# A change to a kernel

A Trainium2 kernel in Tile. Each change is traced through the code before it is run; then its result is given, and at the end why.

## The inputs

From the reference program:

~~~python
D_MODEL = 1024
BATCH = 1
SEQ = 256
DEPTH = 2
CHUNK = 64
N_A = DEPTH // 2
N_B = DEPTH - N_A
N_DENSE = (DEPTH + 1) // 2
N_MOE = DEPTH // 2
GMLP_CHUNK = 128
A_FFN = 6 * D_MODEL
A_HALF = A_FFN // 2
A_GROUPS = 8
A_GROUP_DIM = A_HALF // A_GROUPS
B_HEAD_DIM = 64
B_HEADS = D_MODEL // B_HEAD_DIM
Q_BLOCK = 128
D_FF = ((8 * D_MODEL // 3 + 255) // 256) * 256
N_EXPERTS = 8
TOP_K = 2
D_EXPERT = 7 * D_MODEL // 2
RMS_EPS = 1e-6
NEG_INF = -1e30
kernel_name = "yoco_gmlp_fox_moe_trunk"
_drawn_inputs = setup_inputs
def setup_inputs(seed: int = 0) -> dict:
    key = jax.random.key(seed)
    ks = jax.random.split(key, 24)
    def dense(k, shape, fan_in, s=1.0):
        return jax.random.normal(k, shape, jnp.float32) * (s * fan_in ** -0.5)
    def gain(k, shape):
        return 1.0 + 0.02 * jax.random.normal(k, shape, jnp.float32)
    return {
        "x": jax.random.normal(ks[0], (BATCH, SEQ, D_MODEL), jnp.float32),
        "a_norm_g": gain(ks[1], (N_A, D_MODEL)),
        "a_w_in": dense(ks[2], (N_A, D_MODEL, A_FFN), D_MODEL),
        "a_v_norm_g": gain(ks[3], (N_A, A_HALF)),
        "a_w_spatial": dense(ks[4], (N_A, A_GROUPS, GMLP_CHUNK, GMLP_CHUNK), GMLP_CHUNK, 0.5),
        "a_b_spatial": 1.0 + 0.1 * jax.random.normal(ks[5], (N_A, A_GROUPS, GMLP_CHUNK), jnp.float32),
        "a_w_out": dense(ks[6], (N_A, A_HALF, D_MODEL), A_HALF),
        "f_norm_g": gain(ks[7], (N_DENSE, D_MODEL)),
        "f_w_in": dense(ks[8], (N_DENSE, D_MODEL, 2 * D_FF), D_MODEL),
        "f_w_out": dense(ks[9], (N_DENSE, D_FF, D_MODEL), D_FF),
        "kv_norm_g": gain(ks[10], (D_MODEL,)),
        "kv_w": dense(ks[11], (D_MODEL, 2 * D_MODEL + B_HEADS), D_MODEL),
        "kv_b_f": 4.0 + 0.1 * jax.random.normal(ks[12], (B_HEADS,), jnp.float32),
        "k_norm_g": gain(ks[13], (B_HEAD_DIM,)),
        "b_norm_g": gain(ks[14], (N_B, D_MODEL)),
        "b_w_in": dense(ks[15], (N_B, D_MODEL, 2 * D_MODEL), D_MODEL),
        "q_norm_g": gain(ks[16], (N_B, B_HEAD_DIM)),
        "b_w_out": dense(ks[17], (N_B, D_MODEL, D_MODEL), D_MODEL),
        "m_norm_g": gain(ks[18], (N_MOE, D_MODEL)),
        "m_w_router": dense(ks[19], (N_MOE, D_MODEL, N_EXPERTS), D_MODEL),
        "m_w_in": dense(ks[20], (N_MOE, N_EXPERTS, D_MODEL, 2 * D_EXPERT), D_MODEL),
        "m_w_out": dense(ks[21], (N_MOE, N_EXPERTS, D_EXPERT, D_MODEL), D_EXPERT),
    }
def setup_inputs(seed=0):
    import zlib
    import numpy as np
    out = dict(_drawn_inputs(seed))
    spreads = {}
    factors = {'a_v_norm_g': 3.438,
     'kv_norm_g': 8.0,
     'kv_b_f': 3.807,
     'k_norm_g': 5.066,
     'b_norm_g': 4.507,
     'q_norm_g': 8.0,
     'm_norm_g': 2.68}
    for name, (base, spread) in spreads.items():
        noise = np.random.default_rng([zlib.crc32(name.encode()), seed]).standard_normal(out[name].shape)
        drawn = base * np.exp(spread * noise) if base else spread * noise
        out[name] = __import__('jax').numpy.asarray(drawn.astype(out[name].dtype))
    for name, factor in factors.items():
        out[name] = (out[name] * factor).astype(out[name].dtype)
    return out
~~~

## The kernel

This version passes the check below. Parts that the changes do not touch are left out, as marked.

~~~python
from contextlib import ExitStack
import numpy as np
import concourse.bacc as bacc
import concourse.bass as bass
import concourse.tile as tile
from concourse import mybir
from concourse._compat import with_exitstack
from concourse.bass_utils import run_bass_kernel_spmd
from concourse.masks import make_identity
F32 = mybir.dt.float32
F32R = mybir.dt.float32r
BF16 = mybir.dt.bfloat16
I32 = mybir.dt.int32
U32 = mybir.dt.uint32
AF = mybir.ActivationFunctionType
ALU = mybir.AluOpType
AX = mybir.AxisListType
P = 128
D = 1024
KT = D // P
T = 256
TT = T // P
A_HALF = 3072
GD = 384
NG = 8
D_FF = 2816
NF = D_FF // 256
NH = 16
HD = 64
NE = 8
D_EXP = 3584
NJ = D_EXP // 256
EPS = 1e-6
FAR = 1e30
HE = HD + 2
BIG = TT * NH * HE
UNIT = 2048
HALF = 1024
N_BIG = 14
N_PARTS = 6
MAGIC = float(0x5F3759DF)
class Stream:
    def __init__(self, nc, big, parts_pool, units, depth):
        self.nc, self.big, self.pool, self.units = nc, big, parts_pool, units
        self.raw, self.parts = [], []
        self.low = nc.vector
        self.next = self.col = 0
        self.set_depth(depth)
    def set_depth(self, depth):
        self.depth = depth
        self.fill()
    def fill(self):
        while len(self.raw) < self.depth and self.next < len(self.units):
            u = self.units[self.next]
            self.next += 1
            if callable(u):
                u()
                continue
            f = u.shape[1]
            t = self.big.tile([P, BIG], F32, name="w_raw", tag="big")
            self.nc.sync.dma_start(t[:, :f], u)
            self.raw.append((t, f))
    def split(self):
        rest = self.split_high()
        return bool(rest and rest())
    def split_high(self):
        if not self.raw:
            return None
        t, f = self.raw[0]
        n = f if f <= HALF else f // 2
        src = t[:, self.col : self.col + n]
        hi = self.pool.tile([P, HALF], F32R, name="w_hi", tag="hi")
        lo = self.pool.tile([P, HALF], F32R, name="w_lo", tag="lo")
        self.nc.scalar.copy(hi[:, :n], src)
        self.parts.append((hi[:, :n], lo[:, :n]))
        self.col += n
        done = self.col == f
        if done:
            self.raw.pop(0)
            self.col = 0
        def rest(low=None, fill=True):
            (low or self.low).tensor_sub(lo[:, :n], src, hi[:, :n].bitcast(F32))
            if done and fill:
                self.fill()
            return True
        return rest
    def ahead(self, held=0, limit=N_PARTS):
        while len(self.parts) < min(N_PARTS - held, limit) and self.split():
            pass
    def take(self, held=0, limit=N_PARTS):
        self.ahead(held + 1 if self.parts else held, limit)
        return self.parts.pop(0)
    def take_one(self):
        if not self.parts:
            self.split()
        return self.parts.pop(0)
def phase(nc, pool, size):
    nc.gpsimd.memset(pool.tile([P, size // 4], F32, name="phase"), 0.0)
@with_exitstack
def trunk(ctx: ExitStack, tc: tile.TileContext, a, out):
    nc = tc.nc
    ctx.enter_context(tc.manual_schedule())
    PS = bass.MemoryType.PSUM
    const = ctx.enter_context(tc.tile_pool(name="const", bufs=1))
    bigp = ctx.enter_context(tc.tile_pool(name="bigp", bufs=N_BIG))
    parts_pool = ctx.enter_context(tc.tile_pool(name="parts", bufs=N_PARTS))
    gains = ctx.enter_context(tc.tile_pool(name="gains", bufs=1))
    small = ctx.enter_context(tc.tile_pool(name="small", bufs=2))
    pads = ctx.enter_context(tc.tile_pool(name="pads", bufs=1))
    phase(nc, pads, 64)
    xnp = ctx.enter_context(tc.tile_pool(name="xnp", bufs=4))
    ps_mm = ctx.enter_context(tc.tile_pool(name="psmm", bufs=2, space=PS))
    ps_aux = ctx.enter_context(tc.tile_pool(name="psaux", bufs=2, space=PS))
    ps_acc = ctx.enter_context(tc.tile_pool(name="psacc", bufs=4, space=PS))
    def mm_bank():
        return ps_mm.tile([P, 512], F32, name="mm", tag="mm")
    def aux_bank():
        return ps_aux.tile([P, 512], F32, name="aux", tag="aux")
    def acc_bank():
        return ps_acc.tile([P, 512], F32, name="acc", tag="acc")
    def big(dt, name):
        return bigp.tile([P, BIG], dt, name=name, tag="big")
    def bigT(dt, name):
        return big(dt, name)[:, :UNIT].rearrange("p (k n) -> p k n", k=KT)
    def bigN(dt, name):
        return big(dt, name)[:, :UNIT].rearrange("p (t d) -> p t d", t=TT)
    def tok(t):
        return slice(t * P, (t + 1) * P)
    def mm3(o, x, w, start, stop):
        nc.tensor.matmul(o, x[0], w[0], start=start, stop=False)
        nc.tensor.matmul(o, x[0], w[1], start=False, stop=False)
        nc.tensor.matmul(o, x[1], w[0], start=False, stop=stop)
    side = []
    def pop_side(n=1):
        for _ in range(n):
            if side:
                side.pop(0)()
    gain = {}
    def gain_tile():
        return gains.tile([P, D], F32, name="gain", tag="gain")
    def load_gain(name, eng=nc.sync):
        g = gain_tile()
        eng.dma_start(g, a[name].partition_broadcast(P))
        gain[name] = g
    h = const.tile([P, TT, D], F32, name="h")
    g_a = const.tile([P, KT], F32, name="g_a")
# ... lines 147 to 151 left out
    pa = ga.enter_context(tc.tile_pool(name="pa", bufs=1))
    pb = ga.enter_context(tc.tile_pool(name="pb", bufs=2))
    def load_group(g):
        def go():
            gvs[g] = pb.tile([P, GD], F32, name="gv", tag="gv", bufs=1)
            nc.sync.dma_start(gvs[g], a["a_gv"][g * GD : (g + 1) * GD].partition_broadcast(P))
            wsps[g] = pb.tile([P, P], F32, name="wsp", tag="wsp", bufs=1)
            nc.sync.dma_start(wsps[g], a["a_sp"][g])
        return go
# ... lines 161 to 184 left out
    def moe_units(dense_first):
        r = []
        for s in range(NE * NJ):
            e, j = divmod(s, NJ)
            r += [a["m_in"][e, j, 0], a["m_in"][e, j, 1]]
            if dense_first and s == 2:
                r += [a["m_out"][0, 0]]
            if s > (1 if dense_first else 0):
                r += [a["m_out"][(s - 1) // NJ, (s - 1) % NJ]]
        last = a["m_out"][NE - 1, NJ - 1]
        r += [last[:, :HALF], last[:, HALF:]]
        return r
    units += moe_units(True)
    ws = Stream(nc, bigp, parts_pool, units, 6)
    iota_e = const.tile([P, NE], F32, name="iota_e")
    number = const.tile([P, TT], F32, name="number")
    ssh = const.tile([P, TT], F32, name="ssh")
    spare = const.tile([P, 1], F32, name="spare")
    ident = const.tile([P, P], F32, name="ident")
    make_identity(nc, ident)
    wr = const.tile([P, KT * NE], F32, name="wr")
    wr2 = const.tile([P, KT, 2 * NE], F32R, name="wr2")
    iota_1 = const.tile([P, T], F32, name="iota_1")
    for t, pattern, base, step in (
        (iota_e, [[1, NE]], 0, 0), (iota_1, [[1, T]], 1, 0), (number, [[P, TT]], 1, 1)
    ):
        nc.gpsimd.iota(t, pattern, base=base, channel_multiplier=step, allow_small_or_imprecise_dtypes=True)
    strict = const.tile([P, P], BF16, name="strict")
    ones = const.tile([P, P], BF16, name="ones")
    nc.gpsimd.memset(strict, 1.0)
    nc.gpsimd.memset(ones, 1.0)
    nc.gpsimd.affine_select(strict, strict, [[1, P]], ALU.is_gt, 0.0, base=0, channel_multiplier=-1)
    def router_weights():
        nc.gpsimd.dma_start(wr, a["wr"])
        wr3 = wr.rearrange("p (k n) -> p k n", k=KT)
        nc.scalar.copy(wr2[:, :, :NE], wr3)
        nc.vector.tensor_sub(wr2[:, :, NE:], wr3, wr2[:, :, :NE].bitcast(F32))
    def rsqrt(y, ss, scale, steps=False):
        n = ss.shape[1]
        v = small.tile([P, n], F32, name="rs_v", tag=f"v{n}")
        t = small.tile([P, n], F32, name="rs_t", tag=f"t{n}")
        todo = [
            lambda: nc.vector.tensor_scalar(v, ss, scale, EPS, ALU.mult, ALU.add),
            lambda: nc.vector.tensor_scalar(y.bitcast(I32), v.bitcast(I32), -0.5, MAGIC, ALU.mult, ALU.add),
            lambda: nc.vector.tensor_scalar(v, v, -0.5, None, op0=ALU.mult),
        ]
        def square_(c):
            nc.vector.scalar_tensor_tensor(t[:, c], y[:, c], v[:, c], y[:, c], ALU.mult, ALU.mult)
        def newton(c):
            nc.vector.scalar_tensor_tensor(y[:, c], t[:, c], 1.5, y[:, c], ALU.add, ALU.mult)
        for _ in range(3):
# ... lines 236 to 248 left out
    def square(t, room=None):
        sq = xn_tile() if room is None else room
        nc.scalar.activation(sq, h[:, t, :], AF.Square, accum_out=ssh[:, t : t + 1])
    def times_gain(xn, t, b, g):
        cs = slice(b * 512, (b + 1) * 512)
        nc.vector.tensor_mul(xn[:, cs], h[:, t, cs], g[:, cs])
    def xn_tile():
        return xnp.tile([P, D], F32, name="xn", tag="xn")
    def normed(t, r, g):
        xn = xn_tile()
        nc.vector.scalar_tensor_tensor(xn, h[:, t, :], r[:, t : t + 1], g, ALU.mult, ALU.mult)
        return xn
    def to_T_half(xn, t, x, b):
        pt = aux_bank().rearrange("p (k n) -> p k n", k=4)
        for k in range(4):
            nc.tensor.transpose(pt[:, k], xn[:, (4 * b + k) * P : (4 * b + k + 1) * P], ident)
        oh = x[0][:, 4 * b : 4 * b + 4, tok(t)]
        ol = x[1][:, 4 * b : 4 * b + 4, tok(t)]
        nc.scalar.copy(oh, pt)
        nc.vector.tensor_sub(ol, pt, oh.bitcast(F32))
    def to_T(xn, t, x):
        for b in range(2):
            to_T_half(xn, t, x, b)
    def pairT(name):
        return bigT(F32R, name + "h"), bigT(F32R, name + "l")
    def at(x, k, t):
        return x[0][:, k, tok(t)], x[1][:, k, tok(t)]
    def cols(w, c0, c1):
        return w[0][:, c0:c1], w[1][:, c0:c1]
    def natural(bank, x, n, evac, mid=None):
        ps = [bank() for _ in range(TT)]
        for q in range(4):
            w = ws.take()
            for t in range(TT):
                for k2 in range(2):
                    k = 2 * q + k2
                    mm3(ps[t][:, :n], at(x, k, t), cols(w, k2 * n, (k2 + 1) * n), k == 0, k == KT - 1)
            if mid is not None and q == 1:
                mid()
            pop_side()
        ws.ahead(1)
        for t in range(TT):
            evac(t, ps[t][:, :n])
    def some_k(ps, x, n, w, t, k0, k1):
        for k in range(k0, k1):
            if k // 2 == len(w):
                w.append(ws.take_one())
            c = k % 2 * n
            mm3(ps[t][:, :n], at(x, k, t), cols(w[k // 2], c, c + n), k == 0, k == KT - 1)
    def natural_first(bank, x, n, evac, halves):
        ps = [bank() for _ in range(TT)]
        w = []
        some_k(ps, x, n, w, 0, 0, 4)
        halves[0]()
        ws.split()
        some_k(ps, x, n, w, 0, 4, 8)
        halves[1]()
        ws.ahead(4)
        some_k(ps, x, n, w, 1, 0, 8)
        ws.ahead(1)
        for t in range(TT):
            evac(t, ps[t][:, :n])
    def last_out(part, w, acc, g, x, also=None):
        xn = [xn_tile() for _ in range(TT)]
        def add(t, b):
            hs = h[:, t, b * 512 : (b + 1) * 512]
            nc.vector.tensor_add(hs, hs, acc[t][b])
            times_gain(xn[t], t, b, g)
# ... lines 317 to 332 left out
    def idle():
        for _ in range(5):
            nc.tensor.matmul(nothing, zeros[:, :P], zeros, start=True, stop=True)
# ... lines 336 to 347 left out
        def hi(b):
            nc.scalar.copy(x[0][:, ks[b], tok(t)], xg[:, ks[b]])
        def lo(b, eng):
            eng.tensor_sub(x[1][:, ks[b], tok(t)], xg[:, ks[b]], x[0][:, ks[b], tok(t)].bitcast(F32))
# ... lines 352 to 362 left out
    bs = pa.tile([P, NG], F32, name="bs")
    nc.gpsimd.dma_start(bs, a["a_bs"])
    vbig = [big(F32, "v") for _ in range(4)]
    def vcol(t, c):
        o = ((c % 2) * TT + t) * GD
        return vbig[c // 2][:, o : o + GD]
    ssv = pa.tile([P, TT, NG], F32, name="ssv")
    rstd = None
    def norms():
        nonlocal rstd
        rstd = small.tile([P, TT], F32, name="rstd", tag="rstd")
        rsqrt(rstd, ssh, 1.0 / D)
    def warm(func):
        nc.scalar.activation(spare, spare, func)
    def evac_v(c):
        def go(t, ps):
            nc.scalar.activation(vcol(t, c), ps, AF.Gelu, scale=rstd[:, t : t + 1])
            junk = pb.tile([P, GD], F32, name="junk", tag="junk")
            nc.vector.scalar_tensor_tensor(
                junk, vcol(t, c), 1.0, vcol(t, c), ALU.mult, ALU.mult, accum_out=ssv[:, t, c : c + 1]
            )
        return go
    ps, w = [mm_bank() for _ in range(TT)], []
# ... lines 386 to 403 left out
    ss = pa.tile([P, TT], F32, name="ssum")
    rv = pa.tile([P, TT], F32, name="rv")
# ... lines 406 to 408 left out
    def out_a(g, k, w, t, bs=(0, 1)):
        for b in bs:
            mm3(acc[t][b], at(yT[g], k, t), cols(w, b * 512, (b + 1) * 512), g == 0 and k == 0, g == NG - 1 and k == 2)
    ready = {}
    def prepare(g):
# ... lines 414 to 417 left out
        todo = [(wsp, pb.tile([P, P], F32R, name="wsh", tag="wsh"), pb.tile([P, P], F32R, name="wsl", tag="wsl"))]
        v2 = big(F32R, "vs")
        for t in range(TT):
            vn = pb.tile([P, GD], F32, name="vn", tag="junk")
            nc.vector.scalar_tensor_tensor(vn, vcol(t, g), rv[:, t : t + 1], gv, ALU.mult, ALU.mult)
            todo.append((vn, *(v2[:, (2 * t + i) * GD : (2 * t + i + 1) * GD] for i in range(2))))
        for src, hi, _ in todo:
# ... lines 425 to 431 left out
    def gated(g):
        ut, sp = [], []
        def evac(t, ps):
            u = pb.tile([P, GD], F32, name="u", tag="u")
            nc.scalar.activation(u, ps, AF.Gelu, scale=rstd[:, t : t + 1])
            ut.append(u)
# ... lines 438 to 445 left out
    def transposed_a(g, ys):
        y2 = big(F32R, "y")[:, : 6 * T].rearrange("p (i k n) -> p i k n", i=2, k=3)
        yT[g] = y2[:, 0], y2[:, 1]
        for t in range(TT):
            pt = aux_bank()[:, : 3 * P].rearrange("p (k n) -> p k n", k=3)
            for k in range(3):
                nc.tensor.transpose(pt[:, k], ys[t][:, k * P : (k + 1) * P], ident)
            oh, ol = (y[:, :, tok(t)] for y in yT[g])
            nc.scalar.copy(oh, pt)
            nc.vector.tensor_sub(ol, pt, oh.bitcast(F32))
# ... lines 456 to 471 left out
    halves, _ = last_out(lambda k, w, t, b: out_a(NG - 1, k, w, t, (b,)), w, acc, gain["f_g"], x)
# ... lines 473 to 476 left out
    pb = gf.enter_context(tc.tile_pool(name="fb", bufs=2))
    def swiglu_gate(pool, ps, r, s=None):
        if s is None:
            s = pool.tile([P, 256], F32, name="silu", tag="silu", bufs=1)
        g = pool.tile([P, 256], F32, name="glu", tag="glu")
        nc.scalar.activation(s, ps[:, 0:256], AF.Silu, scale=r)
        nc.vector.scalar_tensor_tensor(g, ps[:, 256:512], r, s, ALU.mult, ALU.mult)
        return g
    gT = {}
    def out_f(c, k, w, t, bs=(0, 1)):
        for b in bs:
            mm3(acc[t][b], at(gT[c], k, t), cols(w, b * 512, (b + 1) * 512), c == 0 and k == 0, c == NF - 1 and k == 1)
    def transposed_f(c, gs):
        gT[c] = (
            pb.tile([P, 2, T], F32R, name="gh", tag="gh"),
            pb.tile([P, 2, T], F32R, name="gl", tag="gl"),
        )
        pt = aux_bank().rearrange("p (k n) -> p k n", k=2)
        for t in range(TT):
            for k in range(2):
                nc.tensor.transpose(pt[:, k, tok(t)], gs[t][:, k * P : (k + 1) * P], ident)
        nc.scalar.copy(gT[c][0], pt)
        nc.vector.tensor_sub(gT[c][1], pt, gT[c][0].bitcast(F32))
    prev = []
    for c in range(NF):
        cur = []
        def evac(t, ps):
            cur.append(swiglu_gate(pb, ps, rstd[:, t : t + 1]))
        if c == 0:
            warm(AF.Silu)
            natural_first(acc_bank, x, 512, evac, [halves[0], lambda: [halves[1](), square(0), square(1), norms()]])
        else:
            natural(mm_bank, x, 512, evac, lambda: transposed_f(c - 1, prev))
            if c == 1:
                acc = [[acc_bank() for _ in range(2)] for _ in range(TT)]
            for k in range(2):
                w = ws.take()
                for t in range(TT):
                    out_f(c - 1, k, w, t)
                if k == 0 and c == NF - 1:
                    transposed_f(c, cur)
        prev = cur
        if c == NF - 3:
            ws.set_depth(4)
    w = {k: ws.take(held=k) for k in range(2)}
    ws.ahead(3)
    x = pairT("xkv")
    halves, _ = last_out(lambda k, w, t, b: out_f(NF - 1, k, w, t, (b,)), w, acc, gain["kv_g"], x)
# ... lines 525 to 527 left out
    pa = gb.enter_context(tc.tile_pool(name="ba", bufs=1))
    pb = gb.enter_context(tc.tile_pool(name="bb", bufs=2))
    p3 = gb.enter_context(tc.tile_pool(name="bc", bufs=3))
    gk = pa.tile([P, HD], F32, name="gk")
    gq = pa.tile([P, HD], F32, name="gq")
    bf = pa.tile([P, NH], F32, name="bf")
    phase(nc, pa, 64)
    wf = pa.tile([P, KT * NH], F32, name="wf")
    nc.gpsimd.dma_start(wf, a["wf"])
    nc.gpsimd.dma_start(gk, a["k_g"].partition_broadcast(P))
    nc.gpsimd.dma_start(gq, a["q_g"].partition_broadcast(P))
    nc.gpsimd.dma_start(bf, a["b_f"].partition_broadcast(P))
    u01 = pa.tile([P, TT, T], F32, name="u01")
    nc.gpsimd.memset(u01, 1.0)
    for t in range(TT):
        nc.gpsimd.affine_select(
            u01[:, t, :], u01[:, t, :], [[1, T]], ALU.is_ge, 0.0, base=-t * P, channel_multiplier=-1
        )
    mask = pa.tile([P, 3 * P], F32, name="mask")
    nc.gpsimd.memset(mask, 0.0)
    for c in (0, 2):
        m = mask[:, c * P : (c + 1) * P]
        nc.gpsimd.affine_select(m, m, [[-1, P]], ALU.is_ge, FAR, base=0, channel_multiplier=1)
    wfh = pa.tile([P, KT, NH], F32R, name="wfh")
    wfl = pa.tile([P, KT, NH], F32R, name="wfl")
    def into(dst, c, scaled):
        def go(t, ps):
            o = dst(t, c)
            ps = ps.rearrange("p (h d) -> p h d", d=HD)
            if scaled:
                nc.scalar.activation(o, ps, AF.Copy, scale=rstd[:, t : t + 1])
            else:
                nc.scalar.copy(o, ps)
        return go
    def head_norm(x, gain_, name):
        ss = pa.tile([P, TT * NH], F32, name=name + "ss")
        r = pa.tile([P, TT * NH], F32, name=name + "r")
        shape = [P, NH, HD]
        def heads(t):
            return x[:, t, :, 0:HD]
        def squares(t):
            sq = xnp.tile([P, D], F32, name="hsq", tag="xn").rearrange("p (h d) -> p h d", d=HD)
            nc.scalar.activation(sq, heads(t), AF.Square)
            nc.vector.tensor_reduce(ss[:, t * NH : (t + 1) * NH], sq, AX.X, ALU.add)
        def by_rstd(t):
            rt = r[:, t * NH : (t + 1) * NH]
            nc.vector.tensor_mul(heads(t), heads(t), rt[:, :, None].to_broadcast(shape))
        def by_gain(t):
            nc.vector.tensor_mul(heads(t), heads(t), gain_[:, None, :].to_broadcast(shape))
        return (
            [lambda t=t: squares(t) for t in range(TT)]
            + [lambda: rsqrt(r, ss, 1.0 / HD)]
            + [lambda t=t: by_rstd(t) for t in range(TT)]
            + [lambda t=t: by_gain(t) for t in range(TT)]
        )
    def heads(name):
        return big(F32, name).rearrange("p (t h d) -> p t h d", t=TT, d=HE)
    def part_of(x):
        return lambda t, c: x[:, t, 8 * c : 8 * c + 8, 0:HD]
    def heads_T(x, xT, hd, bank=aux_bank):
        pt = bank().rearrange("p (k n) -> p k n", k=2)
        for k in range(2):
            for t in range(TT):
                nc.tensor.transpose(pt[:HE, k, tok(t)], x[:, t, hd + k, :], ident)
        i = hd % KT
        nc.scalar.copy(xT[hd // KT][:HE, i : i + 2, :], pt[:HE])
    kn = heads("kn")
    natural_first(mm_bank, x, 512, into(part_of(kn), 0, True), [halves[0], lambda: [halves[1](), square(0), square(1), norms()]])
    xb = pairT("xb")
    xns = {}
    def b_norm(t):
        xns[t] = normed(t, rstd, gain["b_g"])
    fT = pa.tile([NH, T], F32, name="fT")
    def forget():
        wf3 = wf.rearrange("p (k n) -> p k n", k=KT)
        router_weights()
        nc.scalar.copy(wfh, wf3)
        nc.vector.tensor_sub(wfl, wf3, wfh.bitcast(F32))
        nc.vector.tensor_scalar(gq, gq, -(HD**-0.5), None, op0=ALU.mult)
    def forget_mm():
        pf = aux_bank()[:NH, :T]
        for k in range(KT):
            mm3(pf, (wfh[:, k], wfl[:, k]), (x[0][:, k], x[1][:, k]), k == 0, k == KT - 1)
        nc.vector.tensor_copy(fT, pf)
    def sm(name):
        return pa.tile([P, TT, NH], F32, name=name)
    z, e1, s1, s2, q1, lf = sm("z"), sm("e1"), sm("s1"), sm("s2"), sm("q1"), sm("lf")
    def forget_z():
        pz = aux_bank()[:, : TT * NH].rearrange("p (t n) -> p t n", t=TT)
        for t in range(TT):
            nc.tensor.transpose(pz[:, t], fT[:, tok(t)], ident[:NH, :NH])
            nc.vector.scalar_tensor_tensor(z[:, t], pz[:, t], rstd[:, t : t + 1], bf, ALU.mult, ALU.add)
        nc.vector.scalar_tensor_tensor(e1, z, -1.0, z, ALU.mult, ALU.max)
        nc.scalar.activation(e1, e1, AF.Exp, scale=-1.0)
    def forget_log():
        nc.vector.tensor_scalar(s1, e1, 2.0, None, op0=ALU.add)
        nc.vector.reciprocal(s1, s1)
        nc.vector.tensor_mul(s1, s1, e1)
        nc.vector.tensor_mul(s2, s1, s1)
        nc.vector.tensor_scalar(q1, s2, 1.0 / 15, None, op0=ALU.mult)
        for n in (13, 11, 9, 7, 5, 3):
            nc.vector.scalar_tensor_tensor(q1, q1, 1.0 / n, s2, ALU.add, ALU.mult)
        nc.vector.scalar_tensor_tensor(q1, q1, 1.0, s1, ALU.add, ALU.mult)
        nc.vector.tensor_scalar(z, z, 0.0, None, op0=ALU.min)
        nc.vector.scalar_tensor_tensor(lf, q1, -2.0, z, ALU.mult, ALU.add)
    def forget_sum():
        pc = aux_bank()[:, : TT * NH].rearrange("p (t n) -> p t n", t=TT)
        nc.tensor.matmul(pc[:, 0], u01[:, 0, 0:P], lf[:, 0], start=True, stop=True)
        for t in range(TT):
            nc.tensor.matmul(pc[:, 1], u01[:, t, P:T], lf[:, t], start=t == 0, stop=t == TT - 1)
        nc.vector.tensor_scalar(qn[:, :, :, HD], pc, -1.0, None, op0=ALU.mult)
        nc.vector.tensor_copy(kn[:, :, :, HD + 1], pc)
    def both(*fs):
        return lambda: [f() for f in fs]
    side += [
        lambda: b_norm(0),
        both(lambda: b_norm(1), lambda: to_T(xns[0], 0, xb)),
        both(lambda: to_T(xns[1], 1, xb), forget),
        forget_mm,
    ]
    natural(acc_bank, x, 512, into(part_of(kn), 1, True))
    side += head_norm(kn, gk, "k")
    side.insert(2, forget_z)
    side.insert(4, forget_log)
    load_gain("m_g")
    qn = heads("qn")
    nc.gpsimd.memset(qn[:, :, :, HD + 1], 1.0)
    nc.gpsimd.memset(kn[:, :, :, HD], 1.0)
    natural(mm_bank, xb, 512, into(part_of(qn), 0, False))
    side += [forget_sum]
    natural(acc_bank, xb, 512, into(part_of(qn), 1, False))
    ws.set_depth(3)
    kT = [bigT(F32, "kT") for _ in range(2)]
    qpieces = head_norm(qn, gq, "q")
    kpieces = [lambda i=i: heads_T(kn, kT, i) for i in range(0, NH, 2)]
    side += [both(q, *kpieces[i : i + 2]) for q, i in zip(qpieces[:4], range(0, 8, 2))] + qpieces[4:]
    vn = bigN(F32, "vn")
    v_into = [
        into(lambda t, c: vn[:, t, c * 512 : (c + 1) * 512].rearrange("p (h d) -> p h d", d=HD), c, True)
        for c in range(2)
    ]
    natural(mm_bank, x, 512, v_into[0])
    gateT = bigT(F32, "gateT")
    qT = [bigT(F32, "qT") for _ in range(2)]
    todo = list(range(0, NH, 2))
    for db in range(KT):
        w = ws.take()
        pg = acc_bank()[:, :T]
        for k in range(KT):
            mm3(pg, cols(w, k * P, (k + 1) * P), (xb[0][:, k], xb[1][:, k]), k == 0, k == KT - 1)
        nc.scalar.activation(gateT[:, db, :], pg, AF.Sigmoid)
        if side:
            pop_side()
        else:
            heads_T(qn, qT, todo.pop(0))
    warm(AF.Exp)
    og = (bigT(F32R, "ogh"), bigT(F32R, "ogl"))
    ws.set_depth(4)
    work = big(F32, "work")
    def ring(i):
        return work[:, i * 3 * P : (i + 1) * 3 * P]
    blocks = ((0, slice(0, P)), (1, slice(P, 3 * P)))
    def scores(hd):
        ps = aux_bank()[:, : 3 * P]
        q, k = (x[hd // KT][:HE, hd % KT] for x in (qT, kT))
        for t, cs in blocks:
            nc.tensor.matmul(ps[:, cs], q[:, tok(t)], k[:, : (t + 1) * P], start=True, stop=True)
        return ps
    def exps(hd, ps):
        pr = ring(hd % 3)
        mx = p3.tile([P, 2], F32, name="mx", tag="mx")
        dn = p3.tile([P, 2], F32, name="dn", tag="dn")
        for t, cs in blocks:
            nc.vector.tensor_tensor_reduce(
                out=pr[:, cs], in0=ps[:, cs], in1=mask[:, cs], scale=1.0, scalar=FAR,
                op0=ALU.add, op1=ALU.min, accum_out=mx[:, t : t + 1],
            )
        for t, cs in blocks:
            nc.scalar.activation(
                pr[:, cs], pr[:, cs], AF.Exp, bias=mx[:, t : t + 1], scale=-1.0, accum_out=dn[:, t : t + 1]
            )
        return pr, dn
    def probs(pr, dn):
        nc.vector.reciprocal(dn, dn)
        for t, cs in blocks:
            nc.vector.tensor_scalar(pr[:, cs], pr[:, cs], dn[:, t : t + 1], None, op0=ALU.mult)
    def probs_T(hd, pr):
        pt = mm_bank()[:, : 3 * P]
        for c in range(3):
            nc.tensor.transpose(pt[:, c * P : (c + 1) * P], pr[:, c * P : (c + 1) * P], ident)
        pT = ring(3 + hd % 2)
        nc.scalar.copy(pT, pt)
        return pT
    def values(i, po):
        pT = [pTs.pop(2 * i + r) for r in range(2)]
        for t, cs in ((0, slice(0, T)), (1, slice(T, 3 * P))):
            for r in range(2):
                hs = slice((2 * i + r) * HD, (2 * i + r + 1) * HD)
                o = po[r * HD : (r + 1) * HD, t * P : T]
                nc.tensor.matmul(o, vn[:, t, hs], pT[r][:, cs], start=t == 0, stop=t == 1, skip_group_check=True)
    def gated_values(i, po):
        o1 = pb.tile([P, T], F32, name="o1", tag="o1")
        nc.vector.tensor_mul(o1, po[:, :T], gateT[:, i, :])
        nc.gpsimd.tensor_copy(og[0][:, i, :], o1)
        nc.gpsimd.tensor_sub(og[1][:, i, :], o1, og[0][:, i, :].bitcast(F32))
    prs, pTs = {}, {}
    def attend(st):
        if st < NH:
            ps = scores(st)
        pair = 0 <= st - 3 < NH and st % 2 == 0
        if pair:
            po = acc_bank() if st < NH - 1 else aux_bank()
            values((st - 3) // 2, po)
        if 0 <= st - 2 < NH:
            pTs[st - 2] = probs_T(st - 2, prs.pop(st - 2)[0])
        if st < NH:
            prs[st] = exps(st, ps)
        if 0 <= st - 1 < NH:
            probs(*prs[st - 1])
        if pair:
            gated_values((st - 3) // 2, po)
    def last_values():
        ps = [acc_bank() for _ in range(TT)]
        for q in range(4):
            w = ws.take()
            for t in range(TT):
                for k2 in range(2):
                    k = 2 * q + k2
                    mm3(ps[t], at(x, k, t), cols(w, k2 * 512, (k2 + 1) * 512), k == 0, k == KT - 1)
                    if k == KT - 1:
                        v_into[1](t, ps[t])
                    yield
    ws.low = nc.gpsimd
    pieces = last_values()
    for st in range(NH - 1):
        attend(st)
        for _ in range(2 if st < 5 else 1):
            next(pieces, None)
        if todo:
            heads_T(qn, qT, todo.pop(0), acc_bank)
    acc = [[acc_bank() for _ in range(2)] for _ in range(TT)]
    def out_b(k, w, t, bs=(0, 1)):
        for b in bs:
            mm3(acc[t][b], at(og, k, t), cols(w, b * 512, (b + 1) * 512), k == 0, k == KT - 1)
    N_LAST = 3
    for k in range(KT - N_LAST):
        if k < 4:
            attend(NH - 1 + k)
        if k == 3:
            ws.low = nc.vector
            ws.set_depth(10)
        w = ws.take()
        for t in range(TT):
            out_b(k, w, t)
    w = {k: ws.take(held=k - KT + N_LAST) for k in range(KT - N_LAST, KT)}
    ws.ahead(N_LAST)
    xr = pairT("xr")
    xns = {}
    dram = ctx.enter_context(tc.tile_pool(name="dram", bufs=1, space=bass.MemoryType.DRAM))
    x_rows = dram.tile([T, D], F32, name="x_rows")
    def parts_of(xn, t):
        nc.gpsimd.dma_start(x_rows[tok(t), :], xn)
        hi = xnp.tile([P, D], F32R, name="xnh", tag="xn")
        square(t, hi)
        nc.scalar.copy(hi, xn)
        pool, tag = (gains, "gain") if t else (xnp, "xn")
        lo = pool.tile([P, D], F32R, name="xnl", tag=tag)
        nc.vector.tensor_sub(lo, xn, hi.bitcast(F32))
        xns[t] = hi, lo
    _, xn1 = last_out(lambda k, w, t, b: out_b(k, w, t, (b,)), w, acc, gain["m_g"], xr, parts_of)
    gb.close()
    ws.set_depth(11)
    pa = ctx.enter_context(tc.tile_pool(name="ma", bufs=1))
    pb = ctx.enter_context(tc.tile_pool(name="mb", bufs=2))
    phase(nc, pa, 32)
    gate = pa.tile([P, TT, NE], F32, name="gate")
    o1 = pa.tile([P, TT, NE], F32, name="o1m")
    chosen = pa.tile([P, TT, NE], BF16, name="chosen")
    slot = pa.tile([P, TT, NE], F32, name="slot")
    info = pa.tile([P, TT, NE, 6], F32R, name="info")
    most = pa.tile([P, 1], I32, name="most")
    l2 = pa.tile([P, TT, 2, NE], F32, name="l2")
    lg = pa.tile([P, TT, NE], F32, name="rlg")
    top = pa.tile([P, TT, 8], F32, name="top")
    idx = pa.tile([P, TT, 8], U32, name="idx")
    idf = pa.tile([P, TT, 8], F32, name="idf")
    ex = pa.tile([P, TT], F32, name="ex")
    p1 = pa.tile([P, TT], F32, name="p1")
    p2 = pa.tile([P, TT], F32, name="p2")
    mostf = pa.tile([P, 1], F32, name="mostf")
    rm = pa.tile([P, TT], F32, name="rm")
    rms = pa.tile([P, TT, 2], F32R, name="rms")
    r0 = pa.tile([P, 2], F32, name="r0")
    s2 = pa.tile([P, TT, 2], F32, name="s2")
    at_row = pa.tile([P, TT, 2], F32, name="at_row")
    fit = pa.tile([P, TT, 2], F32, name="fit")
    nil = pa.tile([P, 8], F32, name="nil")
    o1s = pa.tile([P, TT, NE], F32, name="o1s")
    place = [pa.tile([P, TT, 2], I32, name=f"place{i}") for i in range(2)]
# ... lines 827 to 830 left out
    def chunk0(t, k0, k1):
        some_k(ps0, xr, 512, w, t, k0, k1)
    root = rsqrt(rm, ssh, 1.0 / D, steps=True)
    def pop_root(n):
        for _ in range(min(n, len(root))):
            root.pop(0)()
    chunk0(0, 0, 4)
    to_T_half(xn1, 1, xr, 0)
# ... lines 839 to 847 left out
    lT = pb.tile([P, T], F32, name="lT", tag="put")[: 2 * NE]
# ... lines 849 to 904 left out
    LAST = NE - 1
    def places(base):
        zero = LAST * P
        sel, room, row = s2, fit, at_row
# ... lines 909 to 919 left out
    def experts(ws, base, before):
        rows_of = dram.tile([LAST * P + 1, D], F32, name=f"rows_of{base}")
        nc.gpsimd.dma_start(rows_of[LAST * P : LAST * P + 1, :].rearrange("o (p f) -> (o p) f", p=P), nil)
        got = {}
        slots = iota_1[:, base : base + P]
        pick, xgs, slot_gate, put, ys, ym, first = {}, {}, {}, {}, {}, {}, {}
        token, xr_, xes = {}, {}, {}
        def choose(p):
            pick[p] = pb.tile([P, TT, 2, P], F32R, name="pick", tag="pick", bufs=1)
            for t in range(TT):
                for r in range(2):
                    e = 2 * p + r
                    nc.vector.tensor_scalar(pick[p][:, t, r], slots, slot[:, t, e : e + 1], None, op0=ALU.is_equal)
        def gather(p, k, bank=aux_bank):
            if p not in xgs:
                xgs[p] = pairT("xg")
# ... lines 936 to 947 left out
        def choose_one(e):
            pick[e // 2] = pb.tile([P, TT, 2, P], F32R, name="pick", tag="pick", bufs=1)
            for t in range(TT):
                nc.vector.tensor_scalar(
                    pick[e // 2][:, t, e % 2], slots, slot[:, t, e : e + 1], None, op0=ALU.is_equal
                )
        def fetch_x(e):
            xr_[e] = big(F32, "xrow")
            nc.gpsimd.indirect_dma_start(
                out=xr_[e][:, :D],
                out_offset=None,
                in_=x_rows[:, :],
                in_offset=bass.IndirectOffsetOnAxis(ap=token[e], axis=0),
            )
        def turn_x(e, b):
            if b == 0:
                x2 = big(F32R, "xe")[:, :UNIT].rearrange("p (i k n) -> p i k n", i=2, k=KT)
                xes[e] = x2[:, 0], x2[:, 1]
            pt = aux_bank().rearrange("p (k n) -> p k n", k=4)
            for k in range(4):
                nc.tensor.transpose(pt[:, k], xr_[e][:, (4 * b + k) * P : (4 * b + k + 1) * P], ident)
            gh, gl = (g[:, 4 * b : 4 * b + 4] for g in xes[e])
            nc.scalar.copy(gh, pt)
            nc.vector.tensor_sub(gl, pt, gh.bitcast(F32))
        def slot_info(e):
# ... lines 973 to 975 left out
            si = pb.tile([P, 6], F32, name="si", tag="si")
            slot_gate[e] = pb.tile([P, 2], F32, name="sg", tag="sg")
            nc.vector.tensor_copy(si, ps)
            nc.vector.tensor_add(slot_gate[e], si[:, 0:2], si[:, 2:4])
            if e >= 2:
                token[e] = pb.tile([P, 1], I32, name="token", tag="token")
                nc.vector.tensor_scalar(token[e], si[:, 4:5], -1.0, 0.0, ALU.add, ALU.max)
            if e == LAST:
                put[e] = pb.tile([P, T], F32R, name="put", tag="put")
                nc.vector.tensor_scalar(put[e], iota_1, si[:, 4:5], None, op0=ALU.is_equal)
        def slot_rms():
            ps = aux_bank()[:, :2]
            for t in range(TT):
                nc.tensor.matmul(ps, pick[0][:, t, 0], rms[:, t], start=t == 0, stop=t == TT - 1)
            slot_gate[0] = r0
            nc.vector.tensor_reduce(slot_gate[0][:, 1:2], ps, AX.X, ALU.add)
        def in_parts(pt):
            gh = pb.tile([P, 2, P], F32R, name="mgh", tag="mgh")
            gl = pb.tile([P, 2, P], F32R, name="mgl", tag="mgl")
            nc.scalar.copy(gh, pt)
            nc.vector.tensor_sub(gl, pt, gh.bitcast(F32))
            return gh, gl
        def transposed_m(g):
            pt = aux_bank()[:, : 2 * P].rearrange("p (k n) -> p k n", k=2)
            for k in range(2):
                nc.tensor.transpose(pt[:, k], g[:, k * P : (k + 1) * P], ident)
            return in_parts(pt)
        def weighted(e, acc, b):
            r = slot_gate[e][:, 0:1]
            if b == 0:
                ym[e] = big(F32R, "ym")
            yh, yl = (ym[e][:, i * 512 : (i + 1) * 512] for i in (b, 2 + b))
            nc.scalar.activation(yh, acc[b], AF.Copy, scale=r)
            nc.vector.scalar_tensor_tensor(yl, acc[b], r, yh.bitcast(F32), ALU.mult, ALU.subtract)
            ys[e, b] = yh, yl
        def stored(e, b, acc):
            cs = slice(b * 512, (b + 1) * 512)
            if b == 0:
                ym[e] = big(F32, "yr")
            nc.scalar.activation(ym[e][:, cs], acc[b], AF.Copy, scale=slot_gate[e][:, 0:1])
            nc.scalar.dma_start(rows_of[e * P : (e + 1) * P, cs], ym[e][:, cs])
        def fetch(t, i):
            if i == 0:
                got[t] = big(F32, "got")
            nc.gpsimd.indirect_dma_start(
                out=got[t][:, i * D : (i + 1) * D],
                out_offset=None,
                in_=rows_of[:, :],
                in_offset=bass.IndirectOffsetOnAxis(ap=place[base // P][:, t, i : i + 1], axis=0),
            )
        def add_got(t, i):
            nc.vector.tensor_add(h[:, t, :], h[:, t, :], got[t][:, i * D : (i + 1) * D])
        def scatter(e, b, t, final):
            cs = slice(b * 512, (b + 1) * 512)
            ps = mm_bank() if final and b else aux_bank()
            for i, y in enumerate(ys[e, b]):
                nc.tensor.matmul(ps, put[e][:, tok(t)], y, start=i == 0, stop=i == 1)
            nc.vector.tensor_add(h[:, t, cs], h[:, t, cs], ps)
            if final:
                nc.sync.dma_start(out[tok(t), cs], h[:, t, cs])
        def leave(e, acc, final):
            if not final:
                r = [lambda b=b: stored(e, b, acc) for b in range(2)]
                if e == LAST - 1:
                    ti = [(t, i) for t in range(TT) for i in range(2)]
                    r += [lambda t=t, i=i: fetch(t, i) for t, i in ti]
                    r += [lambda: None] * 8
                    r += [lambda t=t, i=i: add_got(t, i) for t, i in ti]
                return r
            return [lambda b=b: weighted(e, acc, b) for b in range(2)] + [
                lambda b=b, t=t: scatter(e, b, t, final) for b in range(2) for t in range(TT)
            ]
        def out_m(e, j, acc, g):
            last = j == NJ - 1
            w = [ws.take(held=1 if k == 1 and last else 0) if last else None for k in range(2)]
            order = [(k, b) for b in range(2) for k in range(2)] if last else [(k, b) for k in range(2) for b in range(2)]
            for k, b in order:
                if w[k] is None:
                    w[k] = ws.take()
                mm3(acc[b], (g[0][:, k], g[1][:, k]), cols(w[k], b * 512, (b + 1) * 512), j == 0 and k == 0, last and k == 1)
                if b == 1 and not last:
                    pop_side()
        def first_g():
            room = xnp.tile([P, D], F32R, name="g0", tag="xn")
            gs = [swiglu_gate(pb, ps0[t], rm[:, t : t + 1], pb.tile([P, T], F32, name="silu2", tag="put")) for t in range(TT)]
            for t in range(TT):
                first[t] = [room[:, (2 * t + i) * 256 : (2 * t + i + 1) * 256] for i in range(2)]
                nc.scalar.copy(first[t][0], gs[t])
            for t in range(TT):
                nc.vector.tensor_sub(first[t][1], gs[t], first[t][0].bitcast(F32))
        def first_rows():
            pt = aux_bank().rearrange("p (k n) -> p k n", k=2)
            for k in range(2):
                for t in range(TT):
                    rhs = pick[0][:, t].rearrange("p r n -> p (r n)")
                    for i in range(2):
                        lhs = first[t][i][:, k * P : (k + 1) * P]
                        nc.tensor.matmul(pt[:, k], lhs, rhs, start=t + i == 0, stop=t + i == 2)
            return in_parts(pt[:, :, :P])
# ... lines 1075 to 1144 left out
def kernel(**inputs):
    arrays = layouts(inputs)
    nc = bacc.Bacc("TRN2", target_bir_lowering=False, num_devices=1)
    aps = {}
    for name, x in arrays.items():
        aps[name] = nc.dram_tensor("in_" + name, x.shape, mybir.dt.from_np(x.dtype), kind="ExternalInput").ap()
    out = nc.dram_tensor("out", (T, D), F32, kind="ExternalOutput").ap()
    with tile.TileContext(nc) as tc:
        trunk(tc, aps, out)
    r = run_bass_kernel_spmd(nc, [{"in_" + n: x for n, x in arrays.items()}], core_ids=[0])
    return r.results[0]["out"].reshape(1, T, D)
# ... lines 1156 to 1158 left out
    def k_chunks(w, nc_, n):
        w = w.reshape(2, 4, P, nc_, n).transpose(3, 0, 2, 1, 4)
        return c(w).reshape(nc_, 2, P, 4 * n)
    def ab_chunks(w, f):
        n = f // 256
        w = w.reshape(2, 4, P, 2, n, 256).transpose(4, 0, 2, 1, 3, 5)
        return c(w).reshape(n, 2, P, 4 * 512)
    def rows(w, k):
        return c(w.reshape(-1, k, P, D).transpose(0, 2, 1, 3)).reshape(-1, P, k * D)
# ... lines 1168 to 1194 left out
~~~

## The check

Each version is built for the chip and then run in the instruction-level simulator with its race detector on. The run must end, and the outputs must be finite and agree with the reference within bounds. A version can fail by a data race, a semaphore race, a deadlock, NaN or inf, wrong values, a read of memory that it has not written, or a refusal by the build. The simulator fills memory that was never written with NaN and refuses most reads of bytes that still belong to an earlier tile. Tile gives a tile its slot at its first write; tiles of one tag take their slots in the order in which the code first writes them, while other ready work may be reordered; a deadlock over slots is found when the kernel is built.

## Change 1, to the kernel above

~~~diff
--- before.py
+++ after.py
@@ -32,9 +32,8 @@
 NJ = D_EXP // 256
 EPS = 1e-6
 FAR = 1e30
-HE = HD + 2
-BIG = TT * NH * HE
 UNIT = 2048
+BIG = UNIT
 HALF = 1024
 N_BIG = 14
 N_PARTS = 6
@@ -112,6 +111,7 @@
     ps_mm = ctx.enter_context(tc.tile_pool(name="psmm", bufs=2, space=PS))
     ps_aux = ctx.enter_context(tc.tile_pool(name="psaux", bufs=2, space=PS))
     ps_acc = ctx.enter_context(tc.tile_pool(name="psacc", bufs=4, space=PS))
+    dram = ctx.enter_context(tc.tile_pool(name="dram", bufs=1, space=bass.MemoryType.DRAM))
     def mm_bank():
         return ps_mm.tile([P, 512], F32, name="mm", tag="mm")
     def aux_bank():
@@ -543,11 +543,6 @@
         nc.gpsimd.affine_select(
             u01[:, t, :], u01[:, t, :], [[1, T]], ALU.is_ge, 0.0, base=-t * P, channel_multiplier=-1
         )
-    mask = pa.tile([P, 3 * P], F32, name="mask")
-    nc.gpsimd.memset(mask, 0.0)
-    for c in (0, 2):
-        m = mask[:, c * P : (c + 1) * P]
-        nc.gpsimd.affine_select(m, m, [[-1, P]], ALU.is_ge, FAR, base=0, channel_multiplier=1)
     wfh = pa.tile([P, KT, NH], F32R, name="wfh")
     wfl = pa.tile([P, KT, NH], F32R, name="wfl")
     def into(dst, c, scaled):
@@ -581,16 +576,16 @@
             + [lambda t=t: by_gain(t) for t in range(TT)]
         )
     def heads(name):
-        return big(F32, name).rearrange("p (t h d) -> p t h d", t=TT, d=HE)
+        return big(F32, name)[:, :UNIT].rearrange("p (t h d) -> p t h d", t=TT, d=HD)
     def part_of(x):
         return lambda t, c: x[:, t, 8 * c : 8 * c + 8, 0:HD]
     def heads_T(x, xT, hd, bank=aux_bank):
         pt = bank().rearrange("p (k n) -> p k n", k=2)
         for k in range(2):
             for t in range(TT):
-                nc.tensor.transpose(pt[:HE, k, tok(t)], x[:, t, hd + k, :], ident)
-        i = hd % KT
-        nc.scalar.copy(xT[hd // KT][:HE, i : i + 2, :], pt[:HE])
+                two = x[:, t, hd + 2 * k : hd + 2 * k + 2, :].rearrange("p h d -> p (h d)")
+                nc.tensor.transpose(pt[:, k, tok(t)], two, ident)
+        nc.scalar.copy(xT[:, hd // 2 : hd // 2 + 2, :], pt)
     kn = heads("kn")
     natural_first(mm_bank, x, 512, into(part_of(kn), 0, True), [halves[0], lambda: [halves[1](), square(0), square(1), norms()]])
     xb = pairT("xb")
@@ -630,13 +625,30 @@
         nc.vector.scalar_tensor_tensor(q1, q1, 1.0, s1, ALU.add, ALU.mult)
         nc.vector.tensor_scalar(z, z, 0.0, None, op0=ALU.min)
         nc.vector.scalar_tensor_tensor(lf, q1, -2.0, z, ALU.mult, ALU.add)
+    cT = pa.tile([NH, T], F32, name="cT")
+    c_rows = dram.tile([NH, T], F32, name="c_rows")
+    decay = []
     def forget_sum():
-        pc = aux_bank()[:, : TT * NH].rearrange("p (t n) -> p t n", t=TT)
-        nc.tensor.matmul(pc[:, 0], u01[:, 0, 0:P], lf[:, 0], start=True, stop=True)
-        for t in range(TT):
-            nc.tensor.matmul(pc[:, 1], u01[:, t, P:T], lf[:, t], start=t == 0, stop=t == TT - 1)
-        nc.vector.tensor_scalar(qn[:, :, :, HD], pc, -1.0, None, op0=ALU.mult)
-        nc.vector.tensor_copy(kn[:, :, :, HD + 1], pc)
+        pc = aux_bank()[:NH, :T]
+        nc.tensor.matmul(pc, lf[:, 0], u01[:, 0, :], start=True, stop=False)
+        nc.tensor.matmul(pc[:, P:T], lf[:, 1], u01[:, 1, P:T], start=False, stop=True)
+        nc.vector.tensor_copy(cT, pc)
+        nc.gpsimd.dma_start(c_rows, cT)
+    def spread_decay():
+        for i in range(2):
+            d = big(F32, "decay")
+            nc.gpsimd.dma_start(d[:, :UNIT], c_rows[8 * i : 8 * i + 8, :].rearrange("h t -> (h t)").partition_broadcast(P))
+            decay.append(d[:, :UNIT].rearrange("p (h t) -> p h t", h=8))
+        for d in decay:
+            later = d[:, :, P:T]
+            nc.gpsimd.affine_select(later, later, [[0, 8], [-1, P]], ALU.is_ge, FAR, base=0, channel_multiplier=1)
+    firsts = {}
+    def first_block(hd):
+        if hd < NH:
+            firsts[hd] = p3.tile([P, P], F32, name="m0", tag="m0")
+            nc.gpsimd.affine_select(
+                firsts[hd], decay[hd // 8][:, hd % 8, 0:P], [[-1, P]], ALU.is_ge, FAR, base=0, channel_multiplier=1
+            )
     def both(*fs):
         return lambda: [f() for f in fs]
     side += [
@@ -651,16 +663,13 @@
     side.insert(4, forget_log)
     load_gain("m_g")
     qn = heads("qn")
-    nc.gpsimd.memset(qn[:, :, :, HD + 1], 1.0)
-    nc.gpsimd.memset(kn[:, :, :, HD], 1.0)
     natural(mm_bank, xb, 512, into(part_of(qn), 0, False))
-    side += [forget_sum]
+    side += [forget_sum, spread_decay]
     natural(acc_bank, xb, 512, into(part_of(qn), 1, False))
     ws.set_depth(3)
-    kT = [bigT(F32, "kT") for _ in range(2)]
+    kT = bigT(F32, "kT")
     qpieces = head_norm(qn, gq, "q")
-    kpieces = [lambda i=i: heads_T(kn, kT, i) for i in range(0, NH, 2)]
-    side += [both(q, *kpieces[i : i + 2]) for q, i in zip(qpieces[:4], range(0, 8, 2))] + qpieces[4:]
+    side += [both(q, lambda i=i: heads_T(kn, kT, i)) for q, i in zip(qpieces[:4], range(0, NH, 4))] + qpieces[4:]
     vn = bigN(F32, "vn")
     v_into = [
         into(lambda t, c: vn[:, t, c * 512 : (c + 1) * 512].rearrange("p (h d) -> p h d", d=HD), c, True)
@@ -668,8 +677,8 @@
     ]
     natural(mm_bank, x, 512, v_into[0])
     gateT = bigT(F32, "gateT")
-    qT = [bigT(F32, "qT") for _ in range(2)]
-    todo = list(range(0, NH, 2))
+    qT = bigT(F32, "qT")
+    todo = list(range(0, NH, 4))
     for db in range(KT):
         w = ws.take()
         pg = acc_bank()[:, :T]
@@ -678,30 +687,34 @@
         nc.scalar.activation(gateT[:, db, :], pg, AF.Sigmoid)
         if side:
             pop_side()
-        else:
+        elif todo:
             heads_T(qn, qT, todo.pop(0))
     warm(AF.Exp)
+    for hd in range(2):
+        first_block(hd)
     og = (bigT(F32R, "ogh"), bigT(F32R, "ogl"))
     ws.set_depth(4)
     work = big(F32, "work")
     def ring(i):
         return work[:, i * 3 * P : (i + 1) * 3 * P]
     blocks = ((0, slice(0, P)), (1, slice(P, 3 * P)))
-    def scores(hd):
-        ps = aux_bank()[:, : 3 * P]
-        q, k = (x[hd // KT][:HE, hd % KT] for x in (qT, kT))
+    def scores(i):
+        ps = [aux_bank()[:, : 3 * P] for _ in range(2)]
         for t, cs in blocks:
-            nc.tensor.matmul(ps[:, cs], q[:, tok(t)], k[:, : (t + 1) * P], start=True, stop=True)
+            for r in range(2):
+                rs = slice(r * HD, (r + 1) * HD)
+                nc.tensor.matmul(ps[r][:, cs], qT[rs, i, tok(t)], kT[rs, i, : (t + 1) * P], start=True, stop=True)
         return ps
     def exps(hd, ps):
         pr = ring(hd % 3)
         mx = p3.tile([P, 2], F32, name="mx", tag="mx")
         dn = p3.tile([P, 2], F32, name="dn", tag="dn")
-        for t, cs in blocks:
+        for (t, cs), bias in zip(blocks, (firsts.pop(hd), decay[hd // 8][:, hd % 8, :])):
             nc.vector.tensor_tensor_reduce(
-                out=pr[:, cs], in0=ps[:, cs], in1=mask[:, cs], scale=1.0, scalar=FAR,
+                out=pr[:, cs], in0=ps[:, cs], in1=bias, scale=1.0, scalar=FAR,
                 op0=ALU.add, op1=ALU.min, accum_out=mx[:, t : t + 1],
             )
+        first_block(hd + 2)
         for t, cs in blocks:
             nc.scalar.activation(
                 pr[:, cs], pr[:, cs], AF.Exp, bias=mx[:, t : t + 1], scale=-1.0, accum_out=dn[:, t : t + 1]
@@ -730,10 +743,10 @@
         nc.vector.tensor_mul(o1, po[:, :T], gateT[:, i, :])
         nc.gpsimd.tensor_copy(og[0][:, i, :], o1)
         nc.gpsimd.tensor_sub(og[1][:, i, :], o1, og[0][:, i, :].bitcast(F32))
-    prs, pTs = {}, {}
+    prs, pTs, pss = {}, {}, {}
     def attend(st):
-        if st < NH:
-            ps = scores(st)
+        if st < NH and st % 2 == 0:
+            pss[st], pss[st + 1] = scores(st // 2)
         pair = 0 <= st - 3 < NH and st % 2 == 0
         if pair:
             po = acc_bank() if st < NH - 1 else aux_bank()
@@ -741,7 +754,7 @@
         if 0 <= st - 2 < NH:
             pTs[st - 2] = probs_T(st - 2, prs.pop(st - 2)[0])
         if st < NH:
-            prs[st] = exps(st, ps)
+            prs[st] = exps(st, pss.pop(st))
         if 0 <= st - 1 < NH:
             probs(*prs[st - 1])
         if pair:
@@ -783,7 +796,6 @@
     ws.ahead(N_LAST)
     xr = pairT("xr")
     xns = {}
-    dram = ctx.enter_context(tc.tile_pool(name="dram", bufs=1, space=bass.MemoryType.DRAM))
     x_rows = dram.tile([T, D], F32, name="x_rows")
     def parts_of(xn, t):
         nc.gpsimd.dma_start(x_rows[tok(t), :], xn)
~~~

### Trace

1. The hunks, in order.
- `BIG` falls from 2·16·66 = 2112 to 2048 fp32; every tag "big" tile shrinks.
- The `dram` pool opens earlier, on `ctx`.
- `mask` and its GpSimd writes go.
- `heads` uses d=64; `heads_T` transposes two heads at once into a full aux or acc bank, four heads a call.
- `forget_sum` writes `pc` [16,256], `cT`, `c_rows`; `spread_decay` makes two "big" tiles; `first_block` makes tag "m0" tiles (bufs 3).
- The `qn`/`kn` memsets go; `kT` and `qT` become one tile each; `side` and `todo` change length.
- `scores` takes two aux banks, on partition rows 0-63 and 64-127; `exps` reads `firsts` and `decay`; `attend` calls `scores` on even steps.

2. Do the printed users still fit 2048 columns? `work`: five rings of 384 = 1920. `vbig`: offset 3·384+384 = 1536. `v2` 1536, `y2` 1536, `got` and `ym` 2048. `w_raw` holds `f` columns: `natural` takes four parts of at most 1024, `k_chunks` and `ab_chunks` give 4·512 = 2048, and the `hi` tile of `HALF` columns already caps `f // 2` at 1024. All fit. The unit list and `layouts` are partly left out.

3. Does SBUF grow? "big" saves 14·256 = 3584 bytes and `mask` 1536. Added: `cT` 1024, "m0" 3·512 = 1536. The total falls by 2560 bytes.

4. Does the earlier `dram` pool disturb pool order? It enters `ctx` before `pa = ga.enter_context(...)`, so it encloses the `ga`, `gf`, `gb` stacks; `x_rows` and `rows_of` still find the name.

5. `forget_sum`. First matmul: lhsT `lf[:, 0]` [128,16], rhs `u01[:, 0, :]` [128,256], output [16,256], `start=True`. `u01[p,0,j]` is 1 where j−p ≥ 0, so columns 128-255 get the whole sum of tile 0. The Trainium skill (PSUM — Partial Sum Buffer) states that any matmul write sets the bits of its columns, so the second matmul, `start=False` on columns 128-255, adds; `u01[p,1,j]` is 1 where j−128−p ≥ 0. The result is c[h,j], the inclusive cumulative sum. `lf` is written by `forget_log`: `side` held 9 pieces; `natural(mm_bank, xb, ...)` pops 4, the next pops `forget_log` first. `forget_sum` sits behind it. Could the narrower `stop=True` matmul trip a group check? The old `values` passes `skip_group_check=True`, but there two groups with `start=True` share a bank, on different partitions; here a single group has one start. The Trainium skill does not say what the check covers, so this remains a small risk.

6. The pop schedule. After the two `natural` calls, 8 of 11 are popped; left: `by_gain(1)` of k, `forget_sum`, `spread_decay`. Seven more are added (`both` ×4, `qpieces[4:]` ×3), ten in all. `natural(mm_bank, x, 512, v_into[0])` pops `by_gain(1)`, `forget_sum`, `spread_decay`, `both`#0, so `kn` is fully normed before its first transpose. db 0-2 pop `both` 1-3, db 3-5 pop `by_rstd(1)`, `by_gain(0)`, `by_gain(1)` of q. db 6 and 7 run `heads_T(qn, qT, 0)` and 4, writing `qT` columns 0-3. In the loop, st 0 and st 1 write 4-7. `scores(i)` runs at st = 2i, so i=4 at st 8 finds its column written.

7. `heads_T`. hd=12, k=1: heads 14,15, contiguous because d=64 has no padding, [128,128] in, `pt[:, 1, tok(t)]` out; head 14 lands on partitions 0-63, head 15 on 64-127; the copy writes `xT[:, 6:8, :]`, 512 columns. `scores(7)` reads rows r·64 of column 7 as head 14+r, matching `pss[14], pss[15]`.

8. The arithmetic. Before: ps = −q·k/8 − c_t + c_s. Now ps + bias = −q·k/8 + c_s. The missing c_t is constant along a row, and `exp(−pr + min)` cancels it. |c| stays small: `kv_b_f` is about 15.2, so log-forget values are near zero for most tokens; even sums of some hundreds keep fp32 error small. Masks: `later` keeps where p − j ≥ 0 with pattern `[[0, 8], [-1, P]]`, otherwise FAR; columns 0-127 of `decay` stay unmasked, which block 1 needs. `first_block` writes a masked copy of columns 0-127 out of place for block 0. FAR + score is 1e30, its exp is 0, and the diagonal is always kept, so `dn` ≥ 1.

9. Who writes `decay` before its reads? `tensor_copy(cT, pc)`, DMA to `c_rows` (a pool tile, so tracked), DMA of 8·256 contiguous values broadcast to 128 partitions into `d[:, :UNIT]`, then the select. Each is a tracked read after write. GpSimd touches SBUF only; `tensor_tensor_reduce` has one PSUM input. `c_rows[8:16]` flattens contiguously.

10. Row tiles. The Trainium skill (PSUM — Partial Sum Buffer) warns that writes from different row tiles into one bank collide. `ps[0]` receives only rows 0-63, `ps[1]` only rows 64-127, and `ps = [aux_bank()... for _ in range(2)]` gives two live tiles in distinct banks. `qT[rs]` and `kT[rs]` start at the same partition, 0 or 64. A reused bank is written after its earlier reader releases it.

11. Aux slots (bufs 2). st 0 takes both; `exps(0)` frees one, `exps(1)` at st 1 the other; st 2 takes both. Does anything ask for aux in between? In-loop `heads_T` uses `acc_bank`, `probs_T` uses `mm_bank`, `po` uses acc for st < 15. `scores(7)` runs at st 14; `exps(15)` runs in `attend(15)` at k=0; aux `po` comes at st 16 and 18, after both frees. On TensorE `scores` at st 2 waits for `exps(1)` on VectorE, which needs only `firsts[1]`, ring 1 and earlier work. No cycle forms. Acc: two banks of `last_values` plus one `heads_T` bank at st 0 and 1, fewer than before.

12. "m0" slots. firsts 0,1 are written first; `exps(0)` reads 0 then writes 2; `exps(1)` writes 3 into the slot of 0, whose read is already issued. hd=14,15 call `first_block(16)`, `(17)`, which skip. GpSimd neighbours (`gated_values`, `ws.low`) wait only on work issued earlier in the code.

13. "big" slots (14). At `spread_decay`: x 2, xb 2, kn, qn, raw about 3 to 4, decay 2: 11 to 12; `kT` and `vn` follow: 14 at most, while raw tiles free as `split` proceeds. Gate loop: x 2, xb 2, qn, vn, kT, decay 2, gateT, qT, raw 3 = 14 with `kn` freed after db 2; before that `qT` is unwritten, also 14. The old code held kT 2 and, in this loop, only `qT[0]`: 13. Attention: kT, qT and decay 2 replace kT 2 and qT 2, and `qn` frees at st 1, earlier than before. At db 0: kn, gateT in, qT not yet: 14, against 13 before. That fits, since depth 3 caps raw tiles once the earlier fourth drains; it is the tightest point.

14. Forecast. No certain fault was found. The riskiest new access is the pair of row-tile matmuls, closed by the two `aux_bank()` tiles in `scores`. Residual risks: the group check in step 5, then the exact slot count in step 13. A pass is expected.

Verdict before the run: it passes the check (chance of passing: 70 in 100).

### Result

The version deadlocked.

~~~text
DeadlockException: Deadlock detected!
Tile ogl_4523 (needed by I-4678, InstTensorTensor from kernel.py::745) is waiting for a slot of tag 'big' of pool 'bigp' (bufs=14); all of that tag's slots are held by decay_4173, decay_4175, gateT_4216, kT_4117, ogh_4522, qT_4217, vn_4120, w_raw_4410, w_raw_4479, w_raw_4524, w_raw_4614, work_4526, xkvh_3580, xkvl_3581.
Tile aux_4774 (needed by I-4776, InstMatmult from kernel.py::706) is waiting for a slot of tag 'aux' (without tag= or offset=, a tile's tag is its name) of pool 'psaux' (bufs=2); all of that tag's slots are held by aux_4711, aux_4773.
If the tiles on a line above must be live at the same time, raise bufs= for their tag or give some of them another tag.
  line 1164, in kernel: with tile.TileContext(nc) as tc:
~~~

## Trying a fix

All 14 "big" slots are held: ten named tiles and four `w_raw`. `ogl`, first written by GpSimd in `attend(4)`, is the fifteenth. Step 13 left `og` and `work` out of its attention count. The old code also overran, but `kT[0]` and `qT[0]` died at `scores(7)`, which TensorE reached while GpSimd waited. Now `kT` and `qT` cover all heads, and `decay[0]` needs `first_block(7)`, queued on GpSimd behind `ogl`. `exps(7)` then stalls VectorE, and TensorE stops in `scores(4)` on the message's aux line. Merging `kT` and `qT` and adding `decay` set it off. One slot fewer is needed: x 2, decay 2, kT, qT, vn, gateT, work and og 2 make 11, leaving three raw tiles. Keeping depth 3 supplies that; a fifteenth slot costs 8192 bytes against 2560 saved.

~~~diff
--- before.py
+++ after.py
@@ -694,5 +694,4 @@
         first_block(hd)
     og = (bigT(F32R, "ogh"), bigT(F32R, "ogl"))
-    ws.set_depth(4)
     work = big(F32, "work")
     def ring(i):
~~~

Eleven tiles and three raw tiles fill exactly 14 slots, so `ogl` gets one without waiting for later work. `qn` is gone after st 1, before `ogh`. Every take still finds a raw tile. At `set_depth(10)`, ten raw tiles, two `og` and two `xr` again make 14, and what they wait for is issued earlier. The build stopped before simulation, so the narrower `stop=True` matmul in `forget_sum` remains the main untested risk, with values and races behind it. Chance of passing: 77 in 100.

The patched version passed the check.

The run confirms that depth 3 frees the slot `ogl` lacked, and that the matmul pair of `forget_sum`, kept unchanged, passes; the patched version was not run on a chip. It did not test the argument over `kT[0]` and `qT[0]` in the old code. The patch cures the fault for the check. It gives up one prefetched raw tile until `set_depth(10)`. Raising the depth after `last_values` frees x is another place, untested.

## Why change 1 failed

A tag that asks for one slot more than it has can still be built, provided that some holder is released without work queued behind the waiting instruction. `tc.manual_schedule()` keeps GpSimd's instructions in the written order, and the message fits that order. Before the change, by count and not by a run, `qn` after st 4 and then `kT[0]` and `qT[0]` after `scores(7)` came free with no GpSimd work needed.

On a chip. The build stops while the instructions are being ordered, so no program exists and nothing reaches a chip.

The trace in hindsight. Step 13 went wrong: "Attention: kT, qT and decay 2 replace kT 2 and qT 2, and `qn` frees at st 1". It compared with the old kernel instead of summing, and assumed equal lifetimes. The printed lines give 15 at st 4, so calling db 0 "the tightest point" was false.

Step 12 is false in "GpSimd neighbours ... wait only on work issued earlier": the first write of `og[1]` waits for a slot that only later work would free. Step 11's "No cycle forms" is false too: it tested st 2, while the aux wait arises at st 8.

To carry over. When a change merges, adds or lengthens tiles of a shared pool tag, add up the live tiles at each later first write, prefetch depth included. Where the sum exceeds `bufs`, check that enough holders are released without needing, directly or through another engine, work queued behind the waiting instruction or a tile of that tag that is first written later.
